# A change to a kernel

A Trainium2 kernel in raw Bass. Each change is traced through the code before it is run; then its result is given, and at the end why.

## The inputs

From the reference program:

~~~python
D_MODEL = 1024
BATCH = 1
SEQ = 256
DEPTH = 1
PLE_DIM = 256
MLA_HEADS = 8
QK_NOPE_DIM = 64
QK_ROPE_DIM = 32
V_HEAD_DIM = 64
Q_LORA_RANK = 384
KV_LORA_RANK = 256
ROPE_THETA = 10000.0
Q_BLOCK = 128
CONV_CHANNELS = 512
CONV_WIDTH = 31
MLA_WIDTH = MLA_HEADS * V_HEAD_DIM
D_MIX = MLA_WIDTH + CONV_CHANNELS
IN_PROJ_DIM = Q_LORA_RANK + KV_LORA_RANK + QK_ROPE_DIM + 2 * CONV_CHANNELS
D_FF = 2816
FFN_CONV_WIDTH = 3
NORM_EPS = 1e-6
DEPTH_2 = 2
CHUNK = 64
N_META = 16
DIFF_HEADS = 4
DIFF_HEAD_DIM = 64
DIFF_V_DIM = 2 * DIFF_HEAD_DIM
FOX_HEADS = 8
FOX_HEAD_DIM = 64
DIFF_QK_W = DIFF_HEADS * 2 * DIFF_HEAD_DIM
DIFF_V_W = DIFF_HEADS * DIFF_V_DIM
FOX_W = FOX_HEADS * FOX_HEAD_DIM
EVEN_IN_W = 2 * DIFF_QK_W + DIFF_V_W + 3 * FOX_W + FOX_HEADS
EVEN_MIX_W = DIFF_V_W + FOX_W
RET_HEADS = 4
RET_QK_DIM = D_MODEL // RET_HEADS
RET_V_DIM = 2 * RET_QK_DIM
RET_QK_W = RET_HEADS * RET_QK_DIM
RET_V_W = RET_HEADS * RET_V_DIM
RET_IN_W = 2 * RET_QK_W + 2 * RET_V_W
def setup_inputs(seed=0):
    out = dict(first_inputs(seed))
    for name, value in second_inputs(seed + 1).items():
        if name != "x":
            out[name + "_2"] = value
    return out
def setup_inputs(seed=0):
    import zlib
    import numpy as np
    out = dict(_drawn_inputs(seed))
    spreads = {}
    factors = {'g_q_a': 4.571,
     'g_kv_a': 3.035,
     'conv_b': 3.192,
     'conv_ln_b': 17.382,
     'ffn_dw_b': 8.0,
     'g_ple': 3.215,
     'diff_lambda_2': 5.55,
     'diff_subln_g_2': 35.53,
     'conv_ln_g': 2.726}
    for name, (base, spread) in spreads.items():
        noise = np.random.default_rng([zlib.crc32(name.encode()), seed]).standard_normal(out[name].shape)
        drawn = base * np.exp(spread * noise) if base else spread * noise
        out[name] = __import__('jax').numpy.asarray(drawn.astype(out[name].dtype))
    for name, factor in factors.items():
        out[name] = (out[name] * factor).astype(out[name].dtype)
    return out
~~~

## The kernel

This version passes the check below. Parts that the changes do not touch are left out, as marked.

~~~python
from contextlib import ExitStack
import numpy as np
import concourse.bass as bass
from concourse import mybir
F32 = mybir.dt.float32
F32R = mybir.dt.float32r
I32 = mybir.dt.int32
ALU = mybir.AluOpType
ACT = mybir.ActivationFunctionType
AX = mybir.AxisListType
P = 128
D = 1024
KD = D // P
N1 = 256
META = 16
N2 = N1 + META
HEADS, NOPE, ROPE, VDIM = 8, 64, 32, 64
QHEAD = NOPE + ROPE
QLORA, KVLORA = 384, 256
CONV_C, TAPS = 512, 31
# ... lines 21 to 25 left out
CHUNK = 64
# ... lines 27 to 32 left out
TOK = [(0, 80), (80, 128), (208, 64)]
SEEN = [80, 208, 272]
CH = 2048
# ... lines 36 to 40 left out
C0, P0, E0, PER = {}, {}, {}, {}
CHUNK_END = []
_p = _e = 0
for _name, _nc, _np in STAGES:
    C0[_name], P0[_name], E0[_name], PER[_name] = len(CHUNK_END), _p, _e, max(1, _nc // _np)
    _n = max(_nc, _np)
    CHUNK_END += [_e + (_n * (j + 1)) // _nc if _name != "kv" else _e + _n for j in range(_nc)]
    _p, _e = _p + _np, _e + _n
CHUNKS = len(CHUNK_END)
assert P0["even_dqk"] % 2 == P0["even_v0"] % 2 == P0["even_fqk"] % 2 == 0
# ... lines 51 to 53 left out
def starts(rows):
    at, out = 0, {}
    for name, n in rows:
        out[name] = at
        at += n
    return out, at
# ... lines 60 to 75 stand in the diff
    def up(self, by=1):
        self.n = self.n + by
        return self.n
def wait(eng, sem, value):
    if not isinstance(value, int) or value > 0:
        eng.wait_ge(sem, value)
# ... lines 82 to 89 left out
def build(nc, a, out):
    with ExitStack() as ctx:
        def sb(name, shape, dt=F32):
            return ctx.enter_context(nc.sbuf_tensor(name, shape, dt))
        def sem(name):
            return ctx.enter_context(nc.semaphore(name))
# ... lines 96 to 98 left out
        xh = sb("xh", [P, KD, N2], F32R)
        xl = sb("xl", [P, KD, N2], F32R)
# ... lines 101 to 110 left out
        lnv = sb("lnv", [P, N2])
# ... lines 112 to 118 left out
        fa = sb("fa", [P, 4, N2])
        ident = sb("ident", [P, P])
        ones = sb("ones", [P, P])
        rot = sb("rot", [QHEAD, QHEAD])
        ones_row = sb("ones_row", [8, N2])
        eps = sb("eps", [P, 3])
# ... lines 125 to 179 left out
        qs = e1("qs", [P, 16, N2], F32R)
        ks = e1("ks", [P, 16, N2], F32R)
        ql = nc.alloc_sbuf_tensor_at("ql", [P, KD, N2], F32R, offset=y_at)
        ve = e1("ve", [P, 3, 1024])
        fg = e1("fg", [8, 4, N2])
        fgs = e1("fgs", [104, N2], F32R)
        sel = e1("sel", [104, 8], F32R)
        alibi = e1("alibi", [P, 4, 3, N2])
        mask2 = e1("mask2", [P, 3, N2])
# ... lines 189 to 195 stand in the diff
        rv = r1("rv", [P, 3, RH * RV])
        rs = r1("rs", [P, 2, 3, N2])
        rsq = r1("rsq", [P, 2, N2])
        r_rstd = r1("r_rstd", [P, N2])
        decay = r1("decay", [P, 4, 3, N2])
        r2 = Arena()
# ... lines 202 to 209 left out
        ps = [ctx.enter_context(nc.psum_tensor(f"ps{b}", [P, 512], F32)) for b in range(8)]
        raw_landed = [sem("raw_landed0"), sem("raw_landed1")]
        w_hi_ready, w_lo_ready = sem("w_hi_ready"), sem("w_lo_ready")
        mm_done = sem("mm_done")
        ident_in, g_in, gates_in, rows1_in, x_in, small_in, const_in, table_in, decay_in, pos_in = sem("ident_in"), sem("g_in"), sem("gates_in"), sem("rows1_in"), sem("x_in"), sem("small_in"), sem("const_in"), sem("table_in"), sem("decay_in"), sem("pos_in")
        set_up, cols_t, cols_ready = sem("set_up"), sem("cols_t"), sem("cols_ready")
        xt_done, meta_done, meta_ready, pt_done, p_hi, p_ready = sem("xt_done"), sem("meta_done"), sem("meta_ready"), sem("pt_done"), sem("p_hi"), sem("p_ready")
        tile_ready, sq_ready, acc_ready, stat_ready, rstd_ready = sem("tile_ready"), sem("sq_ready"), sem("acc_ready"), sem("stat_ready"), sem("rstd_ready")
        mu_ready, var_ready, sub_ready, norm_ready, hn_ready, post_ready, h_ready = (sem(n) for n in ("mu_ready", "var_ready", "sub_ready", "norm_ready", "hn_ready", "post_ready", "h_ready"))
        gb_hi, raw_sub, raw_out, raw_ready = sem("gb_hi"), sem("raw_sub"), sem("raw_out"), sem("raw_ready")
        xh_ready, x_ready = sem("xh_ready"), sem("x_ready")
        dve_chain, act_chain, pool_chain = sem("dve_chain"), sem("act_chain"), sem("pool_chain")
        ang_ready, trig_ready = sem("ang_ready"), sem("trig_ready")
        g_scaled, g_sig, conv_in_ready = sem("g_scaled"), sem("g_sig"), sem("conv_in_ready")
        e_copied, e_ready, conv_step2, conv_mul = sem("e_copied"), sem("e_ready"), sem("conv_step2"), sem("conv_mul")
        conv_step, csq_ready, cstat_ready, cmu_ready, cvar_ready, crstd_ready = sem("conv_step"), sem("csq_ready"), sem("cstat_ready"), sem("cmu_ready"), sem("cvar_ready"), sem("crstd_ready")
        cn_ready, silu_ready, c_hi, c_ready = sem("cn_ready"), sem("silu_ready"), sem("c_hi"), sem("c_ready")
# ... lines 227 to 233 stand in the diff
        sel_ready, cum_ready, cum_hi, cum_lo = (sem(n) for n in ("sel_ready", "cum_ready", "cum_hi", "cum_lo"))
        lam_sum, lam_exp, lam_one, lam_done, lam_ready = (sem(n) for n in ("lam_sum", "lam_exp", "lam_one", "lam_done", "lam_ready"))
        oasq_ready, oastat, oarstd, oan, oa_hi, oa_lo, gain_ready, u_inv = (sem(n) for n in ("oasq_ready", "oastat", "oarstd", "oan", "oa_hi", "oa_lo", "gain_ready", "u_inv"))
        relu_ready = sem("relu_ready")
        rqk_ready, rv_ready, rs_done, rs_ready, ro_done, ro_ready, rsq_ready, rstat, r_rstd_ready, ron_ready = (sem(n) for n in ("rqk_ready", "rv_ready", "rs_done", "rs_ready", "ro_done", "ro_ready", "rsq_ready", "rstat", "r_rstd_ready", "ron_ready"))
        silu2_ready, y_mul, y_hi, y_ready = (sem(n) for n in ("silu2_ready", "y_mul", "y_hi", "y_ready"))
        ot_done, ot_ready, stored = sem("ot_done"), sem("ot_ready"), sem("stored")
# ... lines 241 to 244 left out
        def f32(ap):
            return ap.bitcast(F32)
# ... lines 247 to 250 left out
        ALL, LAST = slice(0, N2), slice(META, N2)
# ... lines 252 to 256 left out
        def _(sp):
# ... lines 258 to 261 left out
            def load(c, slot, first, second):
                wait(sp, w_lo_ready, 2 * (c - 1))
                for dst, src in (first, second):
                    sp.dma_start(dst, src).then_inc(raw_landed[slot], 16)
            def view(slot, kt, n):
                return raw[:, slot, 0:kt * n].rearrange("p (k n) -> p k n", k=kt)
            def rows(w, kt):
                return w.rearrange("(k p) n -> p k n", k=kt)
            def columns(c, slot, w, kt, col, n=256):
                half = (kt + 1) // 2
# ... lines 272 to 340 left out
            for n in range(4):
                half, t = n // 2, n % 2
# ... lines 343 to 347 left out
        def _(pool):
            chain = Count()
            def link(ins):
                ins.then_inc(pool_chain, 1)
                pool.wait_ge(pool_chain, chain.up())
# ... lines 353 to 417 left out
            def twice(i):
                for n in range(4):
# ... lines 420 to 429 left out
                    pool.wait_ge(q_twice, 8 * i + 2 * n + 1)
                    nc.gpsimd.tensor_copy(qs[0:64, at(s0 + 1), :], qs[64:P, at(s0 + 1), :]).then_inc(q_twice, 1)
            repeat(pool, 2, twice)
            def hidden(base, cols):
                def low(m, slot):
                    pool.wait_ge(f_hi, base + m + 1)
                    nc.gpsimd.tensor_tensor(fl[:, at(m), cols], fa[:, slot, cols], f32(fh[:, at(m), cols]), ALU.subtract).then_inc(f_ready, 1)
                def turn(i):
                    for u in range(4):
# ... lines 439 to 441 left out
                        nc.gpsimd.tensor_tensor(fa[:, u, cols], ra[:, u, cols], ra[:, u, cols], ALU.mult).then_inc(f_mul, 1)
# ... lines 443 to 450 left out
            sums(S_LN + 1, y, ALL)
            pool.wait_ge(stat_ready, S_LN + 2)
            pool.dma_start(decay[:], a["c_decay"]).then_inc(decay_in, 16)
            def y_low(i):
                for u in range(4):
                    m = 4 * i + u
                    pool.wait_ge(y_hi, m + 1)
                    nc.gpsimd.tensor_tensor(gl[:, at(m), LAST], fa[:, u, LAST], f32(gh[:, at(m), LAST]), ALU.subtract).then_inc(y_ready, 1)
            repeat(pool, 4, y_low)
            sums(S_LN + 2, y, LAST)
            hidden(FT + FT2, LAST)
            sums(S_LN + 3, y, LAST)
        @block.scalar
        def _(act):
            chain = Count()
            def link(ins):
# ... lines 467 to 480 stand in the diff
            def squares(n, k, src, cols=slice(0, N1)):
                act.wait_ge(*((e_copied, k // 2 + 1) if n == S_E else (tile_ready, TILES[n] + k + 1)))
                wait(act, acc_ready, KD * n + k - 1)
                A(sq[:, k % 2, cols], src, ACT.Square).then_inc(sq_ready, 1)
            def rms(n, width=N1):
                act.wait_ge(stat_ready, n + 1)
                nc.scalar.preload_act_table_set("natural_log_exp_and_others")
                link(A(lnv[:, 0:width], ps[4][:, 0:width], ACT.Ln, bias=eps[:, 0:1], scale=1.0 / D))
                A(rstd[:, n % 3, 0:width], lnv[:, 0:width], ACT.Exp, scale=-0.5).then_inc(rstd_ready, 1)
            def layer_stats(n, j, cols):
                w = size(cols)
                act.wait_ge(stat_ready, n + 1)
                link(A(mu[:, cols], ps[5][:, 0:w], ACT.Copy, scale=-1.0 / D))
                A(musq[:, cols], mu[:, cols], ACT.Square).then_inc(mu_ready, 1)
# ... lines 495 to 497 left out
                A(rstd[:, n % 3, cols], lnv[:, cols], ACT.Exp, scale=-0.5).then_inc(rstd_ready, 1)
            def layer_apply(j, k, cols, dst=None):
                g, b = (col1[:, at(R1AT[name] + KD * j + k)] for name in ("ln_g_2", "ln_b_2"))
                act.wait_ge(norm_ready, KD * j + k + 1)
                A(h[:, at(k), cols], y[:, at(k), cols], ACT.Identity, bias=b, scale=g).then_inc(hn_ready, 1)
                if dst is not None:
                    A(dst[:, at(k), cols], y[:, at(k), cols], ACT.Identity, bias=b, scale=g).then_inc(xh_ready, 1)
# ... lines 505 to 511 left out
            for k in range(KD):
                act.wait_ge(tile_ready, k + 1)
                A(xh[:, k, 0:N1], h[:, k, META:], ACT.Copy, scale=g_col[:, k:k + 1]).then_inc(xh_ready, 1)
# ... lines 515 to 656 left out
            for k in range(KD):
                act.wait_ge(h_ready, k + 1)
                A(xh[:, k, 0:N1], h[:, k, META:], ACT.Copy).then_inc(xh_ready, 1)
            nc.scalar.preload_act_table(ACT.Sigmoid)
            for j in range(4):
                p = P0["ple_gate"] + j
                act.wait_ge(mm_done, E0["ple_gate"] + j + 1)
                for m in range(2):
                    k = 2 * j + m
                    wait(act, h_ready, KD + k - 3 if k >= 4 else 0)
# ... lines 667 to 669 left out
                for m in range(2):
                    k = 2 * j + m
                    act.wait_ge(h_ready, KD + k + 1)
                    A(xrh[:, k, 0:N2], h[:, k, :], ACT.Copy).then_inc(xh_ready, 1)
            def qk_high(c, turn, chunk):
                act.wait_ge(mm_done, CHUNK_END[chunk])
                for m in range(2):
                    s0 = 8 * turn + 2 * (2 * (c % 2) + m)
                    for half in range(2):
                        r = slice(64 * half, 64 * half + 64)
                        ins = A((qs if c % 4 < 2 else ks)[r, s0 + half, :], ps[2 * (c % 2) + m][r, 0:N2], ACT.Copy)
                    ins.then_inc(qk_hi, 1)
            for c in range(4):
                qk_high(c, 0, C0["even_dqk"] + c)
                split_at(C0["even_dqk"] + c + 2)
            nc.scalar.preload_act_table_set("natural_log_exp_and_others")
            act.wait_ge(fz_ready, 1)
            link(A(fg[:, 1, :], fg[:, 0, :], ACT.Abs))
            link(A(fg[:, 2, :], fg[:, 1, :], ACT.Exp, scale=-1.0))
            A(fg[:, 3, :], fg[:, 2, :], ACT.Ln, bias=eps[0:8, 2:3]).then_inc(fl_ready, 1)
            act.wait_ge(cum_ready, 1)
            act.wait_ge(sel_ready, 3)
            for r0 in (0, 64):
# ... lines 693 to 699 stand in the diff
                    n, w = TOK[t][1], SEEN[t]
                    act.wait_ge(u_max, i + 1)
                    if i >= P2:
                        if i - P2 in ORDER:
                            act.wait_ge(u_t_done, ORDER[i - P2] + 1)
                        else:
                            act.wait_ge(u_pn, ORDER[i - P2 + 1] + 1)
                    A(p2[0:n, i % P2, 0:w], s2[0:n, i % 2, 0:w], ACT.Exp, bias=small[0:n, i, 1:2], scale=-1.0,
                      accum_out=small[0:n, i, 2:3]).then_inc(u_exp, 1)
                if i >= T_LAG and i - T_LAG in ORDER:
                    t, diff, hd, m = UNITS[i - T_LAG]
                    o = ORDER[i - T_LAG]
                    nq = TOK[t][1]
                    act.wait_ge(u_t_done, o + 1)
                    wait(act, u_pv, o + 1 - PT2)
                    for b in range(t + 1):
                        kn = TOK[b][1]
                        ins = A(pt2[o % PT2][0:kn, b, 0:nq], ps[6 + o % 2][0:kn, P * b:P * b + nq], ACT.Copy)
                    ins.then_inc(u_pT, 1)
                if i >= V_LAG and i - V_LAG in ORDER:
# ... lines 720 to 756 stand in the diff
                        split_at(C0[name] + per * i + q + 2)
                    if i == 0 and j < 3:
                        raw_columns(j)
                    if j < 3:
                        for k in (2 * i, 2 * i + 1):
                            act.wait_ge(tile_ready, TILES[n] + k + 1)
                            A(xrh[:, k, cols], y[:, k, cols], ACT.Copy, scale=c1("ln_g_2", KD * j + k)).then_inc(xh_ready, 1)
                    for k in (2 * i, 2 * i + 1):
                        squares(n, k, y[:, k, cols], cols)
                    split_at(C0[name] + per * i + per - 1 + 2)
            def ffn_up(name, base, j, cols):
                def turn(i):
                    for u in range(2):
# ... lines 770 to 772 left out
                        for m in range(2):
                            t = 4 * i + 2 * u + m
                            act.wait_ge(raw_ready, base - FT + (16 if j else 0) + t + 1)
                            A(ra[:, 2 * u + m, cols], rw[:, 2 * u + m, cols], ACT.Relu, bias=b_col[:, 2 * u + m:2 * u + m + 1]).then_inc(relu_ready, 1)
# ... lines 777 to 780 left out
                def high(t, slot):
                    act.wait_ge(f_mul, base + t + 1)
                    A(fh[:, at(t), cols], fa[:, slot, cols], ACT.Copy).then_inc(f_hi, 1)
# ... lines 784 to 789 left out
            for c in range(8):
# ... lines 791 to 794 left out
                for m in range(2):
                    slot = 2 * (c % 2) + m
# ... lines 797 to 805 left out
            for hd in range(RH):
                for q in range(4):
                    n = 4 * hd + q
                    act.wait_ge(ro_done, n + 1)
                    A(rqk[:, hd, q, LAST], ps[6 + n % 2][:, 0:N1], ACT.Copy).then_inc(ro_ready, 1)
                    act.wait_ge(ro_ready, n + 1)
                    wait(act, rstat, n - 1)
                    A(rsq[:, n % 2, LAST], rqk[:, hd, q, LAST], ACT.Square).then_inc(rsq_ready, 1)
                act.wait_ge(rstat, 4 * hd + 4)
                wait(act, ron_ready, hd)
                link(A(lnv[:, LAST], ps[hd % 2][:, 0:N1], ACT.Ln, bias=eps[:, 0:1], scale=1.0 / RV))
                A(r_rstd[:, LAST], lnv[:, LAST], ACT.Exp, scale=-0.5).then_inc(r_rstd_ready, 1)
            nc.scalar.preload_act_table(ACT.Silu)
            def ret_gate(i):
                for u in range(2):
                    act.wait_ge(mm_done, E0["ret_g"] + 2 * i + u + 1)
                    for m in range(2):
                        A(ra[:, 2 * u + m, LAST], ps[2 * ((P0["ret_g"] + u) % 2) + m][:, 0:N1], ACT.Silu).then_inc(silu2_ready, 1)
                    split_in("ret_g", i, 2, u)
                    for m in range(2):
                        t = 4 * i + 2 * u + m
                        act.wait_ge(y_mul, t + 1)
                        A(gh[:, at(t), LAST], fa[:, 2 * u + m, LAST], ACT.Copy).then_inc(y_hi, 1)
# ... lines 829 to 833 left out
            for k in range(KD):
                layer_apply(3, k, LAST)
        @block.vector
        def _(dve):
            V = nc.vector
            chain = Count()
# ... lines 840 to 853 stand in the diff
            def x_low(done, k, src, gain=None, dst=(xh, xl), cols=None):
                hi, lo = (v[:, at(k), cols or slice(0, src.shape[-1])] for v in dst)
                dve.wait_ge(xh_ready, done + k + 1)
                if gain is None:
                    V.tensor_tensor(lo, src, f32(hi), ALU.subtract).then_inc(x_ready, 1)
                else:
                    V.scalar_tensor_tensor(lo, src, gain, f32(hi), ALU.mult, ALU.subtract).then_inc(x_ready, 1)
            dve.wait_ge(cols_t, 1)
            V.tensor_copy(g_col[:, :], ps[0][:, 0:KD]).then_inc(cols_ready, 1)
            for k in range(KD):
# ... lines 864 to 867 left out
                if k == 5:
                    split_at(0)
# ... lines 870 to 881 left out
            V.tensor_tensor(pl[:, :, :], ps[6][:, :].rearrange("p (k n) -> p k n", k=2), f32(ph[:, :, :]), ALU.subtract).then_inc(p_ready, 1)
# ... lines 883 to 902 left out
            steps = [(m, tap) for tap in range(TAPS) for m in (0, 1)]
# ... lines 904 to 1107 left out
            def qk_low(c, turn):
                for m in range(2):
                    n = 2 * (c % 2) + m
                    s0 = 8 * turn + 2 * n
                    bank = ps[2 * (c % 2) + m]
# ... lines 1113 to 1119 left out
                    ins.then_inc(qk_ready, 1)
            def value_tiles(dst, b, j, ready):
                for t, (r0, bank, c) in enumerate([(0, b, 0), (0, b, 256), (64, b + 1, 0)]):
                    n = TOK[t][1]
                    V.tensor_copy(dst[0:n, t, at(256 * j, 256)], ps[bank][r0:r0 + n, c:c + 256]).then_inc(ready, 1)
            for c in range(4):
                qk_low(c, 0)
                split_at(C0["even_dqk"] + c + 2)
# ... lines 1128 to 1130 left out
            link(V.scalar_tensor_tensor(fg[:, 1, :], fg[:, 0, :], 0.0, fg[:, 3, :], ALU.min, ALU.subtract))
            link(V.tensor_tensor_scan(fg[:, 2, :], ones_row[:, :], fg[:, 1, :], 0.0, ALU.mult, ALU.add))
            V.tensor_scalar(fg[:, 0, :], fg[:, 2, :], -1.0 / SC2, None, ALU.mult).then_inc(cum_ready, 1)
            dve.wait_ge(cum_hi, 2)
            for r0 in (0, 64):
                V.tensor_tensor(fgs[r0 + 32:r0 + 40, :], fg[:, 0, :], f32(fgs[0:8, :]), ALU.subtract).then_inc(cum_lo, 1)
# ... lines 1137 to 1143 stand in the diff
                    n, w = TOK[t][1], SEEN[t]
                    dve.wait_ge(u_s_done, i + 1)
                    wait(dve, u_exp, i - 1)
                    mask = alibi[0:n, hd, t, 0:w] if diff else mask2[0:n, t, 0:w]
                    V.tensor_tensor_reduce(s2[0:n, i % 2, 0:w], ps[score_bank(i)][0:n, 0:w], mask, -SC2, 3.0e38,
                                           ALU.add, ALU.min, small[0:n, i, 1:2]).then_inc(u_max, 1)
                if 1 <= i <= len(UNITS):
                    u = i - 1
                    t, diff, hd, m = UNITS[u]
                    n, w = TOK[t][1], SEEN[t]
                    pu, inv = p2[0:n, u % P2, 0:w], small[0:n, u, 3:4]
                    dve.wait_ge(u_exp, u + 1)
                    link(V.reciprocal(inv, small[0:n, u, 2:3]))
                    if diff and m == 1:
                        link(V.tensor_tensor(inv, inv, neg_lam[0:n, :], ALU.mult))
                        dve.wait_ge(u_alone, ORDER[u] + 1)
# ... lines 1160 to 1197 stand in the diff
                dve.wait_ge(rstd_ready, n + 1)
            def layer_apply(n, j, k, cols):
                V.tensor_tensor(y[:, at(k), cols], y[:, at(k), cols], mu[:, cols], ALU.add).then_inc(sub_ready, 1)
                dve.wait_ge(sub_ready, KD * j + k + 1)
                V.tensor_tensor(y[:, at(k), cols], y[:, at(k), cols], rstd[:, n % 3, cols], ALU.mult).then_inc(norm_ready, 1)
            def raw_tiles(event, bank, slot, n, done, used, cols):
                w = size(cols)
                dve.wait_ge(mm_done, event)
                wait(dve, raw_ready, done)
                for m in range(2):
                    V.scalar_tensor_tensor(ta[:, m, cols], mu[:, cols], ps[bank + m][:, w:w + 1], ps[bank + m][:, 0:w], ALU.mult, ALU.add).then_inc(raw_sub, 1)
                wait(dve, *used)
                for m in range(2):
                    ins = V.tensor_copy(b_col[:, slot + m:slot + m + 1], ps[bank + m][:, w + 1:w + 2])
                ins.then_inc(raw_out, 1)
                for m in range(2):
                    dve.wait_ge(raw_sub, done + m + 1)
                    V.tensor_tensor(rw[:, slot + m, cols], ta[:, m, cols], rstd[:, n % 3, cols], ALU.mult).then_inc(raw_ready, 1)
# ... lines 1216 to 1243 left out
                    value_tiles(rv, 2 * ((P0["ret_v"] + u) % 2), 2 * i + u, rv_ready)
# ... lines 1245 to 1280 left out
            for n in range(4):
                half, t = n // 2, n % 2
# ... lines 1283 to 1285 left out
        def _(pe):
            T = nc.tensor
            rows_x, rows_q, rows_r, rows_f, rows_g = (xh, xl), (qxh, qxl), (xrh, xrl), (fh, fl), (gh, gl)
            def three(dst, w, x, first, last):
                T.matmul(dst, w[0], x[0], start=first, stop=False)
                T.matmul(dst, w[0], x[1], start=False, stop=False)
                return T.matmul(dst, w[1], x[0], start=False, stop=last)
            def tile(slot, at0, n):
                return whi[:, slot, at0:at0 + n], wlo[:, slot, at0:at0 + n]
            def product(c, slot, outs, x, at_x, cols, kt=KD, k0=0, first=True, last=True, ready=None, order=None):
                order = order or range(kt)
                halves = 0
                for n, k in enumerate(order):
                    half = 1 if (k + 1) * cols <= CH // 2 else 2
                    if half > halves:
                        pe.wait_ge(w_lo_ready, 2 * c + half)
                        halves = half
# ... lines 1303 to 1456 left out
            T.matmul(ps[6][:, 0:1], ones[0:1, :], lam_s[:, 4:5], start=True, stop=True).then_inc(lam_done, 1)
            outputs("mix_out", 2, TOK1, rows_x, mixed, tile_ready, lambda j: TILES[S_MIX] + 2 * j + 2 if not isinstance(j, int) or j >= 0 else 0)
            pe.wait_ge(p_ready, 1)
            pe.wait_ge(w_lo_ready, 2 * (C0["ple"] + 1))
            for j in range(4):
# ... lines 1462 to 1466 left out
                ins.then_inc(mm_done, 1)
# ... lines 1468 to 1470 left out
            outputs("gate_up", FT // 2, TOK1, rows_x, x_from(X_FFN), gv_scaled, lambda j: j + 1, behind=lambda: stat(S_PRE))
            pe.wait_ge(gv_scaled, FT)
            kts = (8, 8, 6)
            for j in range(4):
                pe.wait_ge(tile_ready, TILES[S_FFN] + 2 * j - 2)
                for q, kt in enumerate(kts):
                    c = C0["down"] + 3 * j + q
                    product(c, c % 2, pair("down", j, N1), rows_f, TOK1, 256, kt=kt, k0=8 * q, first=q == 0, last=q == 2,
                            ready=f_from(0) if j == 0 else None).then_inc(mm_done, 1)
                if j == 1:
                    stat(S_E)
# ... lines 1482 to 1521 stand in the diff
                    ins.then_inc(u_t_done, 1)
                if i >= V_LAG and i - V_LAG in ORDER:
# ... lines 1524 to 1546 stand in the diff
            pe.wait_ge(qk_ready, 8)
# ... lines 1548 to 1574 stand in the diff
                        ready=even_mix if j == 0 else None).then_inc(mm_done, 1)
            def raw(cols):
                return slice(cols.start, N2 + 2)
            def mlp(j, layer, x0, raw0, hidden0, cols):
                outputs(f"ffn_up{layer}", FT2 // 4, raw(cols), rows_r, x_from(x0), raw_out,
                        lambda t: raw0 + t + 1 if not isinstance(t, int) or t >= 0 else 0, behind=lambda: stat(S_LN + j, cols))
                pe.wait_ge(raw_out, raw0 + FT2 // 2)
                outputs_deep(f"ffn_down{layer}", S_LN + j + 1, cols, rows_f, FT2, f_from(hidden0))
            mlp(0, 0, X_LN0, 0, FT, ALL)
            raw_from = lambda j: FT2 // 2 + j + 1
            outputs("ret_qk", 2, raw(LAST), rows_r, x_from(X_LN1), raw_out, raw_from, behind=lambda: stat(S_LN + 1, ALL))
            outputs("ret_qk", 2, raw(ALL), rows_r, None, raw_out, raw_from, first=4)
            pe.wait_ge(raw_out, FT2 // 2 + 8)
            pe.wait_ge(x_ready, X_RET + KD)
# ... lines 1589 to 1596 stand in the diff
            pe.wait_ge(rv_ready, 24)
            pe.wait_ge(rqk_ready, 16)
            def ret_scores(hd):
                for st in range(3):
                    u = 3 * hd + st
                    t0, sn = TOK[st]
                    wait(pe, rs_ready, u - 1)
                    tq = max(t0, META)
                    for kt in range(2):
                        ins = T.matmul(ps[4 + u % 2][0:sn, tq:N2], rqk[:, hd, 2 + kt, t0:t0 + sn], rqk[:, hd, kt, tq:N2], start=kt == 0, stop=kt == 1)
                    ins.then_inc(rs_done, 1)
            def ret_stat(n):
                hd = n // 4
                pe.wait_ge(rsq_ready, n + 1)
                wait(pe, r_rstd_ready, hd - 1)
                T.matmul(ps[hd % 2][:, 0:N1], ones[:, :], rsq[:, n % 2, LAST], start=n % 4 == 0, stop=n % 4 == 3).then_inc(rstat, 1)
            ret_scores(0)
            for hd in range(RH):
# ... lines 1615 to 1617 left out
                for q in range(4):
                    n = 4 * hd + q
                    wait(pe, ro_ready, n - 1)
# ... lines 1621 to 1644 left out
def constants():
    c = {"c_ident": np.eye(P)}
    rot = np.zeros((QHEAD, QHEAD))
    half = ROPE // 2
# ... lines 1649 to 1655 left out
    chunk = (pos + CHUNK - META) // CHUNK
    mask2, alibi, decay = np.zeros((P, 3, N2)), np.zeros((P, 4, 3, N2)), np.zeros((P, 4, 3, N2))
    for t, (q0, n) in enumerate(TOK):
# ... lines 1659 to 1661 left out
        for hd in range(4):
# ... lines 1663 to 1680 left out
~~~

## The check

Each version is built for the chip and then run in the instruction-level simulator with its race detector on. The run must end, and the outputs must be finite and agree with the reference within bounds. A version can fail by a data race, a semaphore race, a deadlock, NaN or inf, wrong values, a read of memory that it has not written, or a refusal by the build. The simulator fills memory that was never written with NaN and refuses most reads of bytes that still belong to an earlier tile.

## Change 1, to the kernel above

~~~diff
--- before.py
+++ after.py
@@ -60,16 +60,19 @@
 R1AT, R1N = starts(ROWS1)
 R2AT, R2N = starts(ROWS2)
 UNITS = [(t, True, h, m) for t in (2, 1, 0) for h in range(4) for m in range(2)] + \
-        [(t, False, h, 0) for t in (2, 1, 0) for h in range(8)]
+        [(t, False, h, 0) for h0 in (0, 4) for t in (2, 1, 0) for h in range(h0, h0 + 4)]
 OUTS = [i for i, (t, d, h, m) in enumerate(UNITS) if not d or m == 1]
 ORDER = {i: n for n, i in enumerate(OUTS)}
 T_LAG, V_LAG = 4, 5
-LOW_LAG = 1
+P2, PT2 = 4, 3
 DIFF = 24
-NORM = DIFF + V_LAG
-P2, PT2 = 4, 3
+WITH = [range(4 * c, 4 * c + 4) for c in range(6)] + [range(24, 29), range(29, 36)]
+ALONE = WITH[-1].stop
+EVAC_AT, HI_AT, LO_AT = 0, (1, 2), (1, 2)
+LEAD = 2
+NORM = ALONE
 def score_bank(i):
-    return 4 + i % 2 if i < DIFF else (4, 5, 0)[i % 3]
+    return 4 + i % 2 if i < ALONE else (4, 5, 0, 2)[i % 4]
 class Count:
     def __init__(self, n=0):
         self.n = n
@@ -189,7 +192,7 @@
         s2, p2, oa = ta, ra, rw
         pt2 = [mem.rearrange("p (k n) -> p k n", k=3) for mem in
                (e_mem[:, 4 * N2:4 * N2 + 3 * P], e_mem[:, 4 * N2 + 3 * P:4 * N2 + 6 * P], sq[:, :, :].rearrange("p k n -> p (k n)")[:, 0:3 * P])]
-        oasq = fa
+        oasq, of = fa, y
         r1 = Arena()
         rqk = r1("rqk", [P, RH, 4, N2])
         r2_at = r1.at
@@ -227,7 +230,7 @@
         qkv_ready, sq6_ready, lstat_ready, lrstd_ready, ln_ready, krot_done, krope_ready = sem("qkv_ready"), sem("sq6_ready"), sem("lstat_ready"), sem("lrstd_ready"), sem("ln_ready"), sem("krot_done"), sem("krope_ready")
         q_ready, qrot_done, qrope_ready, k_ready, v_ready = sem("q_ready"), sem("qrot_done"), sem("qrope_ready"), sem("k_ready"), sem("v_ready")
         s_done, max_ready, bias_ready, p_exp, pn_ready, t_done, pT_ready, pv_done, o_hi, o_ready = (sem(n) for n in ("s_done", "max_ready", "bias_ready", "p_exp", "pn_ready", "t_done", "pT_ready", "pv_done", "o_hi", "o_ready"))
-        u_s_done, u_max, u_exp, u_alone, u_pn, u_t_done, u_pT, u_pv, u_ohi, u_o = (sem(n) for n in ("u_s_done", "u_max", "u_exp", "u_alone", "u_pn", "u_t_done", "u_pT", "u_pv", "u_ohi", "u_o"))
+        u_s_done, u_max, u_exp, u_alone, u_pn, u_t_done, u_pT, u_pv, u_out, u_fhi, u_flo = (sem(n) for n in ("u_s_done", "u_max", "u_exp", "u_alone", "u_pn", "u_t_done", "u_pT", "u_pv", "u_out", "u_fhi", "u_flo"))
         gv_scaled, t0_ready, t1_ready, taps_ready, ge_ready, f_mul, f_hi, f_ready = (sem(n) for n in ("gv_scaled", "t0_ready", "t1_ready", "taps_ready", "ge_ready", "f_mul", "f_hi", "f_ready"))
         sig_ready = sem("sig_ready")
         qk_hi, q_twice, qk_ready, ve_ready, fb_done, fz_ready, fl_ready = (sem(n) for n in ("qk_hi", "q_twice", "qk_ready", "ve_ready", "fb_done", "fz_ready", "fl_ready"))
@@ -467,14 +470,14 @@
                 ins.then_inc(act_chain, 1)
                 act.wait_ge(act_chain, chain.up())
             A = nc.scalar.activation
-            def split_hi(slot, use, used):
+            def split_hi(slot, use, used, halves=(0, 1)):
                 act.wait_ge(raw_landed[slot], 32 * (use + 1))
                 wait(act, mm_done, used)
-                for s in range(2):
+                for s in halves:
                     A(whi[:, slot, s * 1024:s * 1024 + 1024], raw[:, slot, s * 1024:s * 1024 + 1024], ACT.Copy).then_inc(w_hi_ready, 1)
-            def split_at(c):
+            def split_at(c, halves=(0, 1)):
                 if c < CHUNKS:
-                    split_hi(c % 2, c // 2, CHUNK_END[c - 2] if c >= 2 else 0)
+                    split_hi(c % 2, c // 2, CHUNK_END[c - 2] if c >= 2 else 0, halves)
             def split_in(name, i, per, k):
                 c = C0[name] + 2 + k
                 split_hi(c % 2, c // 2 + per // 2 * i, CHUNK_END[c - 2] + per * i)
@@ -693,7 +696,7 @@
                 A(fgs[r0:r0 + 8, :], fg[:, 0, :], ACT.Copy).then_inc(cum_hi, 1)
             def even_unit(i):
                 diff_norm(i - NORM)
-                if i == DIFF + 4:
+                if i == ALONE + 4:
                     split_at(C0["even_out"] + 1)
                 if i < len(UNITS):
                     t, diff, hd, m = UNITS[i]
@@ -720,37 +723,40 @@
                     t, diff, hd, m = UNITS[i - V_LAG]
                     o = ORDER[i - V_LAG]
                     q0, nq = TOK[t]
-                    if diff:
-                        act.wait_ge(u_pv, o + 1)
-                        A(oa[:, hd, q0:q0 + nq], ps[6 + o % 2][:, 3 * P:3 * P + nq], ACT.Copy).then_inc(u_ohi, 1)
-                    elif hd % 2 == 1:
-                        g = 12 + (o - 12) // 2
-                        act.wait_ge(u_pv, o + 1)
-                        A(xh[:, 4 + hd // 2, q0:q0 + nq], ps[2 + g % 2][:, 0:nq], ACT.Copy).then_inc(u_ohi, 1)
+                    r = slice(0, P) if diff else slice(64 * (hd % 2), 64 * (hd % 2) + 64)
+                    act.wait_ge(u_pv, o + 1)
+                    A((oa if diff else of)[r, hd if diff else hd // 2, q0:q0 + nq], ps[6 + o % 2][r, 3 * P:3 * P + nq], ACT.Copy).then_inc(u_out, 1)
+                if i == ALONE + 2:
+                    forget_high(0)
+            def forget_high(j):
+                act.wait_ge(u_out, 24 + 12 * j)
+                for k in (2 * j, 2 * j + 1):
+                    A(xh[:, 4 + k, :], of[:, k, :], ACT.Copy).then_inc(u_fhi, 1)
             def diff_norm(n):
-                if n in (0, 2, 4, 6):
-                    hd = n // 2
-                    act.wait_ge(u_ohi, 12)
-                    A(oasq[:, hd, :], oa[:, hd, :], ACT.Square).then_inc(oasq_ready, 1)
-                if n - 2 in (0, 2, 4, 6):
-                    hd = (n - 2) // 2
+                if 0 <= n < 4:
+                    act.wait_ge(u_out, 12)
+                    A(oasq[:, n, :], oa[:, n, :], ACT.Square).then_inc(oasq_ready, 1)
+                if 0 <= n - 2 < 4:
+                    hd = n - 2
                     act.wait_ge(oastat, hd + 1)
                     wait(act, oarstd, hd)
-                    link(A(lnv[:, :], ps[1][:, 0:N2], ACT.Ln, bias=eps[:, 0:1], scale=1.0 / P))
+                    link(A(lnv[:, :], ps[(1, 3)[hd % 2]][:, 0:N2], ACT.Ln, bias=eps[:, 0:1], scale=1.0 / P))
                     A(oasq[:, hd, :], lnv[:, :], ACT.Exp, scale=-0.5).then_inc(oarstd, 1)
-                if n - 5 in (0, 2, 4, 6):
-                    hd = (n - 5) // 2
+                if 0 <= n - 4 < 4:
+                    hd = n - 4
                     act.wait_ge(oan, hd + 1)
                     A(xh[:, hd, :], oa[:, hd, :], ACT.Copy).then_inc(oa_hi, 1)
             for c in range(8):
-                for i in range(3 * c, 3 * c + 3):
+                for k, i in enumerate(WITH[c]):
                     even_unit(i)
-                if 2 <= c < 6:
-                    qk_high(c + 2, 1, C0["even_v0"] + c)
-                if c < 7:
-                    split_at(C0["even_v0"] + c + 2)
-            for i in range(DIFF, len(UNITS) + V_LAG):
+                    if c >= 1 and k == EVAC_AT and 2 <= c - 1 < 6:
+                        qk_high(c + 1, 1, C0["even_v0"] + c - 1)
+                    for half in range(2):
+                        if c >= 1 and k == HI_AT[half]:
+                            split_at(C0["even_v0"] + c + 1, (half,))
+            for i in range(ALONE, len(UNITS) + V_LAG):
                 even_unit(i)
+            forget_high(1)
             def residual(n, name, per, j, cols):
                 for i in range(4):
                     for q in range(per - 1):
@@ -840,14 +846,14 @@
             def link(ins):
                 ins.then_inc(dve_chain, 1)
                 dve.wait_ge(dve_chain, chain.up())
-            def split_lo(c, slot):
-                for s in range(2):
+            def split_lo(c, slot, halves=(0, 1)):
+                for s in halves:
                     dve.wait_ge(w_hi_ready, 2 * c + s + 1)
                     V.tensor_tensor(wlo[:, slot, s * 1024:s * 1024 + 1024], raw[:, slot, s * 1024:s * 1024 + 1024],
                                     f32(whi[:, slot, s * 1024:s * 1024 + 1024]), ALU.subtract).then_inc(w_lo_ready, 1)
-            def split_at(c):
+            def split_at(c, halves=(0, 1)):
                 if c < CHUNKS:
-                    split_lo(c, c % 2)
+                    split_lo(c, c % 2, halves)
             def split_in(name, i, per, k):
                 c = C0[name] + 2 + k
                 split_lo(c + per * i, c % 2)
@@ -1137,7 +1143,7 @@
             dve.wait_ge(table_in, 32)
             def even_unit(i):
                 diff_norm(i - NORM)
-                if i == DIFF + 4:
+                if i == ALONE + 4:
                     split_at(C0["even_out"] + 1)
                 if i < len(UNITS):
                     t, diff, hd, m = UNITS[i]
@@ -1160,38 +1166,42 @@
                         V.scalar_tensor_tensor(pu, pu, inv, p2[0:n, (u - 1) % P2, 0:w], ALU.mult, ALU.add).then_inc(u_pn, 1)
                     else:
                         V.tensor_scalar(pu, pu, inv, None, ALU.mult).then_inc(u_alone if diff else u_pn, 1)
-                if i >= V_LAG + LOW_LAG:
-                    t, diff, hd, m = UNITS[i - V_LAG - LOW_LAG]
-                    if not diff and hd % 2 == 1:
-                        g = 12 + (ORDER[i - V_LAG - LOW_LAG] - 12) // 2
-                        q0, nq = TOK[t]
-                        dve.wait_ge(u_ohi, g + 1)
-                        V.tensor_tensor(xl[:, 4 + hd // 2, q0:q0 + nq], ps[2 + g % 2][:, 0:nq], f32(xh[:, 4 + hd // 2, q0:q0 + nq]),
-                                        ALU.subtract).then_inc(u_o, 1)
+                if i == ALONE + 3:
+                    forget_low(0)
+            def forget_low(j):
+                for k in (2 * j, 2 * j + 1):
+                    dve.wait_ge(u_fhi, k + 1)
+                    V.tensor_tensor(xl[:, 4 + k, :], of[:, k, :], f32(xh[:, 4 + k, :]), ALU.subtract).then_inc(u_flo, 1)
             sub_gain = small[:, 63, 0:1]
             V.tensor_scalar(sub_gain, c2("diff_subln_g_2", 0), 1.0 - LAM_INIT, None, ALU.mult).then_inc(gain_ready, 1)
             def diff_norm(n):
-                if n - 3 in (0, 2, 4, 6):
-                    hd = (n - 3) // 2
+                if 0 <= n - 3 < 4:
+                    hd = n - 3
                     dve.wait_ge(gain_ready, 1)
                     dve.wait_ge(oarstd, hd + 1)
                     V.scalar_tensor_tensor(oa[:, hd, :], oa[:, hd, :], sub_gain, oasq[:, hd, :], ALU.mult, ALU.mult).then_inc(oan, 1)
-                if n - 6 in (0, 2, 4, 6):
-                    hd = (n - 6) // 2
+                if 0 <= n - 5 < 4:
+                    hd = n - 5
                     dve.wait_ge(oa_hi, hd + 1)
                     V.tensor_tensor(xl[:, hd, :], oa[:, hd, :], f32(xh[:, hd, :]), ALU.subtract).then_inc(oa_lo, 1)
-            for c in range(8):
-                for i in range(3 * c, 3 * c + 3):
-                    even_unit(i)
+            def evacuate(c):
                 if 2 <= c < 6:
                     qk_low(c + 2, 1)
                 else:
                     dve.wait_ge(mm_done, CHUNK_END[C0["even_v0"] + c])
                     value_tiles(ve, 2 * (c % 2), c if c < 2 else c - 4, ve_ready)
-                if c < 7:
-                    split_at(C0["even_v0"] + c + 2)
-            for i in range(DIFF, len(UNITS) + V_LAG + LOW_LAG):
+            for c in range(8):
+                for k, i in enumerate(WITH[c]):
+                    even_unit(i)
+                    if c >= 1 and k == EVAC_AT:
+                        evacuate(c - 1)
+                    for half in range(2):
+                        if c >= 1 and k == LO_AT[half]:
+                            split_at(C0["even_v0"] + c + 1, (half,))
+            evacuate(7)
+            for i in range(ALONE, len(UNITS) + V_LAG):
                 even_unit(i)
+            forget_low(1)
             def layer_var(n, j, cols):
                 dve.wait_ge(mu_ready, j + 1)
                 V.scalar_tensor_tensor(var[:, cols], ps[4][:, 0:size(cols)], 1.0 / D, musq[:, cols], ALU.mult, ALU.subtract).then_inc(var_ready, 1)
@@ -1482,40 +1492,53 @@
             stat(S_FFN)
             outputs("ple_gate", 2, TOK1, rows_x, x_from(X_PLE), sig_ready, lambda j: 2 * j + 2)
             outputs("even_dqk", 2, ALL, rows_r, x_from(X_B), qk_ready, lambda j: 2 * j + 2)
-            def value_products(slot, b, x):
-                for q0, bank, c in ((0, b, 0), (TOK[1][0], b, 256), (N2 - P, b + 1, 0)):
+            def value_products(c, slot, b, x):
+                for q0, bank, c0 in ((0, b, 0), (TOK[1][0], b, 256), (N2 - P, b + 1, 0)):
                     for k in range(KD):
-                        ins = three(ps[bank][:, c:c + 256], [v[:, k, q0:q0 + P] for v in x], tile(slot, 256 * k, 256), k == 0, k == KD - 1)
-                    yield ins
+                        if q0 == 0 and k % 4 == 0:
+                            pe.wait_ge(w_lo_ready, 2 * c + 1 + k // 4)
+                        yield three(ps[bank][:, c0:c0 + 256], [v[:, k, q0:q0 + P] for v in x], tile(slot, 256 * k, 256), k == 0, k == KD - 1)
+            def qk_products(c, slot, b, x):
+                for k in range(KD):
+                    if k % 4 == 0:
+                        pe.wait_ge(w_lo_ready, 2 * c + 1 + k // 4)
+                    for m in range(2):
+                        yield three(ps[b + m][:, 0:N2], tile(slot, 256 * k + P * m, P), [v[:, k, ALL] for v in x], k == 0, k == KD - 1)
             pe.wait_ge(gates_in, 32)
             for k in range(KD):
                 ins = T.matmul(ps[7][0:8, 0:N2], wf[:, k, :], h[:, k, :], start=k == 0, stop=k == KD - 1)
             ins.then_inc(fb_done, 1)
-            def even_unit(i):
+            def scores(i):
+                t, diff, hd, m = UNITS[i]
+                (q0, n), w = TOK[t], SEEN[t]
                 if i == DIFF:
                     pe.wait_ge(qk_ready, 16)
                     pe.wait_ge(q_twice, 16)
-                if i == DIFF + 2:
+                    pe.wait_ge(cum_lo, 2)
+                if i == ALONE + 2:
                     pe.wait_ge(ve_ready, 12)
-                if i < len(UNITS):
-                    t, diff, hd, m = UNITS[i]
-                    (q0, n), w = TOK[t], SEEN[t]
-                    wait(pe, u_max, i - 1 if i < DIFF + 2 else i - 2)
-                    s = ps[score_bank(i)][0:n, 0:w]
-                    unit = 2 * hd + m if diff else 8 + hd
-                    r = slice(64 * (unit % 2), 64 * (unit % 2) + 64)
-                    T.matmul(s, qs[:, unit, q0:q0 + n], ks[:, unit, 0:w], start=True, stop=False)
-                    ins = T.matmul(s, ql[r, unit // 2, q0:q0 + n], ks[r, unit, 0:w], start=False, stop=diff)
-                    if not diff:
-                        pe.wait_ge(cum_lo, 2)
-                        rows = slice(r.start, r.start + 40)
-                        ins = T.matmul(s, sel[rows, hd:hd + 1].broadcast_to([40, n]), fgs[rows, 0:w], start=False, stop=True)
-                    ins.then_inc(u_s_done, 1)
+                wait(pe, u_max, i - 1 if i < ALONE + 2 else i - 3)
+                s = ps[score_bank(i)][0:n, 0:w]
+                unit = 2 * hd + m if diff else 8 + hd
+                r = slice(64 * (unit % 2), 64 * (unit % 2) + 64)
+                T.matmul(s, qs[:, unit, q0:q0 + n], ks[:, unit, 0:w], start=True, stop=False)
+                ins = T.matmul(s, ql[r, unit // 2, q0:q0 + n], ks[r, unit, 0:w], start=False, stop=diff)
+                if not diff:
+                    rows = slice(r.start, r.start + 40)
+                    ins = T.matmul(s, sel[rows, hd:hd + 1].broadcast_to([40, n]), fgs[rows, 0:w], start=False, stop=True)
+                ins.then_inc(u_s_done, 1)
+            def even_unit(i):
+                ahead = 0 if i < ALONE else LEAD
+                if i == ALONE:
+                    for lead in range(LEAD):
+                        scores(i + lead)
+                if i + ahead < len(UNITS):
+                    scores(i + ahead)
                 if i >= T_LAG and i - T_LAG in ORDER:
                     t, o = UNITS[i - T_LAG][0], ORDER[i - T_LAG]
                     nq = TOK[t][1]
                     pe.wait_ge(u_pn, o + 1)
-                    wait(pe, u_ohi if o < 14 else u_pT, o - 1)
+                    wait(pe, u_out, o - 1)
                     for b in range(t + 1):
                         k0, kn = TOK[b]
                         ins = T.transpose(ps[6 + o % 2][0:kn, P * b:P * b + nq], p2[0:nq, (i - T_LAG) % P2, k0:k0 + kn], ident[0:nq, 0:nq])
@@ -1524,23 +1547,23 @@
                     t, diff, hd, m = UNITS[i - V_LAG]
                     o, nq = ORDER[i - V_LAG], TOK[UNITS[i - V_LAG][0]][1]
                     pe.wait_ge(u_pT, o + 1)
+                    if o in VALUES:
+                        pe.wait_ge(ve_ready, VALUES[o])
                     if diff:
-                        dst, v0, vn = ps[6 + o % 2][:, 3 * P:3 * P + nq], P * hd, P
-                        if o == 0:
-                            pe.wait_ge(ve_ready, 6)
+                        r, v0, vn = slice(0, P), P * hd, P
                     else:
-                        g, v0, vn = 12 + (o - 12) // 2, 512 + 64 * hd, 64
-                        dst = ps[2 + g % 2][64 * (hd % 2):64 * (hd % 2) + 64, 0:nq]
-                        wait(pe, u_o, g - 13)
+                        r, v0, vn = slice(64 * (hd % 2), 64 * (hd % 2) + 64), 512 + 64 * hd, 64
+                    dst = ps[6 + o % 2][r, 3 * P:3 * P + nq]
                     for b in range(t + 1):
                         kn = TOK[b][1]
                         ins = T.matmul(dst, ve[0:kn, b, v0:v0 + vn], pt2[o % PT2][0:kn, b, 0:nq], start=b == 0, stop=b == t)
                     ins.then_inc(u_pv, 1)
-                n = i - NORM - 1
-                if n in (0, 2, 4, 6):
-                    pe.wait_ge(oasq_ready, n // 2 + 1)
-                    wait(pe, oarstd, n // 2)
-                    T.matmul(ps[1][:, 0:N2], ones[:, :], oasq[:, n // 2, :], start=True, stop=True).then_inc(oastat, 1)
+                hd = i - NORM - 1
+                if 0 <= hd < 4:
+                    pe.wait_ge(oasq_ready, hd + 1)
+                    wait(pe, oarstd, hd - 1)
+                    T.matmul(ps[(1, 3)[hd % 2]][:, 0:N2], ones[:, :], oasq[:, hd, :], start=True, stop=True).then_inc(oastat, 1)
+            VALUES = {0: 3, 2: 6, 12: 9, 24: 12}
             freed = [(qk_ready, 6), (qk_ready, 8), (ve_ready, 3), (ve_ready, 6), (qk_ready, 10), (qk_ready, 12), (qk_ready, 14), (qk_ready, 16)]
             pe.wait_ge(fz_ready, 1)
             pe.wait_ge(q_twice, 8)
@@ -1548,27 +1571,19 @@
             for c in range(8):
                 chunk = C0["even_v0"] + c
                 pe.wait_ge(*freed[c])
-                if 2 <= c < 6:
-                    for k in range(KD):
-                        pe.wait_ge(w_lo_ready, 2 * chunk + 1 + k // 4)
-                        for m in range(2):
-                            ins = three(ps[2 * (c % 2) + m][:, 0:N2], tile(chunk % 2, 256 * k + P * m, P), [v[:, k, ALL] for v in rows_r], k == 0, k == KD - 1)
-                        if k == KD - 1:
-                            ins.then_inc(mm_done, 1)
-                        if k in (2, 5, 7):
-                            even_unit(3 * c + (2, 5, 7).index(k))
-                else:
-                    pe.wait_ge(w_lo_ready, 2 * (chunk + 1))
-                    for t, ins in enumerate(value_products(chunk % 2, 2 * (c % 2), rows_r)):
-                        if t == 2:
-                            ins.then_inc(mm_done, 1)
-                        even_unit(3 * c + t)
-            for i in range(DIFF, len(UNITS) + V_LAG):
+                steps, products = (2 * KD, qk_products) if 2 <= c < 6 else (3 * KD, value_products)
+                for n, ins in enumerate(products(chunk, chunk % 2, 2 * (c % 2), rows_r)):
+                    if n + 1 == steps:
+                        ins.then_inc(mm_done, 1)
+                    for k, i in enumerate(WITH[c]):
+                        if n + 1 == steps * (k + 1) // len(WITH[c]):
+                            even_unit(i)
+            for i in range(ALONE, len(UNITS) + V_LAG):
                 even_unit(i)
             pe.wait_ge(u_max, len(UNITS))
             pe.wait_ge(oarstd, 4)
             def even_mix(k):
-                pe.wait_ge(oa_lo, k + 1) if k < 4 else pe.wait_ge(u_o, 12)
+                pe.wait_ge(oa_lo, k + 1) if k < 4 else pe.wait_ge(u_flo, k - 3)
             for j in range(4):
                 wait(pe, tile_ready, TILES[S_LN] + 2 * (j - 1) if j >= 2 else 0)
                 product(C0["even_out"] + j, (C0["even_out"] + j) % 2, pair("even_out", j, N2), rows_x, ALL, 256,
@@ -1589,8 +1604,7 @@
             def ret_values(i):
                 for u in range(2):
                     wait(pe, rv_ready, 3 * (2 * i + u - 1))
-                    pe.wait_ge(w_lo_ready, 2 * (C0["ret_v"] + 2 * i + u + 1))
-                    for ins in value_products((C0["ret_v"] + u) % 2, 2 * ((P0["ret_v"] + u) % 2), rows_x):
+                    for ins in value_products(C0["ret_v"] + 2 * i + u, (C0["ret_v"] + u) % 2, 2 * ((P0["ret_v"] + u) % 2), rows_x):
                         pass
                     ins.then_inc(mm_done, 1)
             repeat(pe, 4, ret_values)
~~~

### Trace

1. The diff, hunk by hunk.
- Tables: forget units are reordered (heads 0-3, then 4-7). `WITH` gives each chunk its units, `ALONE` = 36, and score banks become 4,5,0,2 from unit 36 on.
- `of = y` is a new alias; `u_ohi`/`u_o` become `u_out`, `u_fhi`, `u_flo`.
- ACT and DVE: `split_hi`/`split_lo`/`split_at` take halves.
- ACT `even_unit`: every output goes to `oa` or `of` from banks 6/7 at column 384. `forget_high` is added, and `diff_norm` alternates banks 1 and 3.
- ACT chunk loop: units come from `WITH[c]`, with evacuation of chunk c-1 after the first unit.
- DVE: `forget_low` and `evacuate` are added, with the same loop order.
- PE: product generators yield per step, `scores` is split out, `VALUES` sets the ve waits, and units are interleaved by step count.
- PE `even_mix` waits `u_flo`; `ret_values` uses the new generator.

2. Tables. There are 24 diff units (0..23) and 24 forget units (24..47). `WITH` is 0-3, 4-7, ..., 20-23, then 24-28 for c=6 and 29-35 for c=7. `OUTS` holds 12 diff outputs plus 24 forget outputs, 36 in all. So `u_out` 24 covers forget heads 0-3 and 36 covers all, which matches `24 + 12 * j`.

3. Score banks: can a score overwrite one not yet reduced? For i<38 the previous user of the bank is i-2, and `u_max >= i-1` covers it: unit 36 follows 34 on bank 4, and 37 follows 35 on bank 5. Unit 38 is the first on bank 0 and 39 the first on bank 2; `if i == ALONE + 2: pe.wait_ge(ve_ready, 12)` waits for both value chunks to be evacuated. Unit 40 follows 36 and needs 37 = i-3. The banks hold.

4. Statistics banks 1 and 3. The first write is at i=37. By then PE has passed `scores(38)` inside `even_unit(36)`, so `ve_ready` 12 was met, which clears both banks. Head 2 reuses bank 1 after `oarstd` 1, which follows the Ln read. This is ordered.

5. Splits. The dqk loop reaches `C0["even_dqk"] + 5`, which is v0+1 with four dqk chunks. At c=1 the new loop calls `split_at(C0["even_v0"] + 2)`, half 0 at k=1 and half 1 at k=2; c=7 reaches v0+8. No chunk is skipped, and the increments stay two per chunk, as PE's `2 * c + 1 + k // 4` expects.

6. Chunk boundaries, first trips. `freed[2]` needs `ve_ready` 3, from `evacuate(0)`, which DVE runs at c=1 after unit 4. PE scores unit 4 within chunk 1 (step 24*1//4 = 6) without needing that evacuation, so DVE gets past. PV for o=0 (unit 1) comes at i=6 and wants `ve_ready` 3; DVE's work at unit 4 has no dependence on i=6. For o=2 (unit 5) PV is at i=10 in c=2 and wants 6, supplied after DVE's unit 8. These close.

7. Middle trips. `qk_low` increments `qk_ready` inside `for m in range(2)`, two per call, so the four turn-0 calls give 8, as `pe.wait_ge(qk_ready, 8)` agrees. `evacuate(2)` at c=3 makes 10, `evacuate(3)` at c=4 makes 12, and `evacuate(4)` at c=5 makes 14. `freed[4]`=10, `freed[5]`=12 and `freed[6]`=14 are each met: chunk 6 can begin.

8. Chunk 6: who brings `qk_ready` to 16? Only `qk_low(7, 1)`, called as `evacuate(5)`. DVE's loop reads `even_unit(i)` first and then `if c >= 1 and k == EVAC_AT: evacuate(c - 1)`. At c=6, k=0, i is 24, so `evacuate(5)` stands after `even_unit(24)` in DVE's program.

9. What does DVE's `even_unit(24)` wait for? `diff_norm(24-36)` does nothing, and 24 is not ALONE+4. Next comes `dve.wait_ge(u_s_done, i + 1)`, which is 25. Each `scores` call increments `u_s_done` once, so value 25 needs PE's `scores(24)`.

10. What does PE's `scores(24)` wait for? In chunk 6, steps = 24 and five units; after step 24*1//5 = 4, PE calls `even_unit(24)`. Since 24 < ALONE, `ahead` is 0 and `scores(24)` runs. With `DIFF` = 24 it begins `pe.wait_ge(qk_ready, 16)`, before any matmul of the unit. At that point the counter stands at 14.

11. Could another engine lift it? ACT calls `qk_high(7, 1, ...)` also after its own `even_unit(24)`, which holds `act.wait_ge(u_max, 25)`; `u_max` 25 comes from DVE's reduction behind the blocked wait. So even the high half is not written, and `qk_hi` stays short. The printed Pool code increments `q_twice`, not `qk_ready`. Lines 1113 to 1119 of `qk_low` are left out, but the printed targets 8, 10, 12, 14, 16 fit two increments per call.

12. Can DVE overtake its own wait? The Trainium skill's VectorE and ScalarE queues are strict FIFO, and each engine follows one instruction stream, so the later `qk_low` cannot start. PE's reorder reaches only LDWEIGHTS, so its semaphore wait cannot be skipped either. The cycle is: DVE waits for PE's score of unit 24, PE waits for `qk_ready` 16, and that increment lies later in DVE's program. Before the change unit 24 came after the whole chunk loop, when all evacuations had been issued; moving it into chunk 6 removed that order.

13. Remaining places. `u_out` replaces `u_ohi`/`u_pT` before a transpose: waiting `u_out >= o-1` covers output o-2 on the same bank. PV of o=12 is at i=29, with `ve_ready` 9 from `evacuate(6)` after DVE's unit 29; PE issues `scores(29)` earlier in the same call, so that one would not block. For `of`, ACT copies only the 64 rows of each head half, and 24 outputs fill k=0,1 over 272 columns (64+128+80), so `forget_high(0)` would read written bytes.

14. Weighing. The cycle at unit 24 is met on every schedule, since it depends only on program order and counts. Nothing found earlier fails first. Unless an unseen line raises `qk_ready`, the kernel should stop with PE, DVE and ACT waiting on one another in chunk 6: a deadlock.

Verdict before the run: it deadlocks (chance of passing: 4 in 100).

### Result

The version deadlocked.

~~~text
DeadlockException: Deadlock detected!
simulate(): machine quiescent with 5 timeline(s) still parked — deadlock:
  Core 0: DVE waits for PE, PE waits for DVE.
  The program has branches, so an instruction said to be still to come may never run.
  Core 0: DVE is stuck at I-5063 (EventSemaphore, just before kernel.py:1154): u_s_done (Sem186) is 24 and must be >= 25. PE I-9102 (Matmult, kernel.py:1528) would add 1, but comes 4 instructions after I-9098, where PE is stuck; 23 more instructions would add to it.
  Core 0: PE is stuck at I-9098 (EventSemaphore, just before kernel.py:1524): qk_ready (Sem208) is 14 and must be >= 16. DVE I-5074 (TensorTensor, kernel.py:1125) would add 1, but comes 8 instructions after I-5063, where DVE is stuck; 1 more instruction would add to it.
  Core 0: ACT is stuck at I-2589 (EventSemaphore, just before kernel.py:710): u_max (Sem187) is 24 and must be >= 25. DVE I-12906 (ISA, kernel.py:1154) would add 1, but comes 2 instructions after I-5063, where DVE is stuck; 23 more instructions would add to it.
  Core 0: PL is stuck at I-1160 (EventSemaphore, just before kernel.py:368): sq_ready (Sem125) is 40 and must be >= 41. ACT I-2886 (Activation, kernel.py:487) would add 1, but comes 194 instructions after I-2589, where ACT is stuck; 31 more instructions would add to it.
  Core 0: SP is stuck at I-318 (DMACopy, kernel.py:268): w_lo_ready (Sem103) is 128 and must be >= 130. DVE I-5086 (TensorTensor, kernel.py:852) would add 1, but comes 16 instructions after I-5063, where DVE is stuck; 137 more instructions would add to it.
~~~

## Trying a fix

Steps 8 to 12 found it: DVE's u_s_done 25 and PE's qk_ready 16 (at 14) are that cycle. Evacuation must precede the unit on ACT and DVE. The same slip: `forget_high(0)` waits u_out 24 at unit 38, where ACT has reached 22; unit 40 completes it.

~~~diff
--- before.py
+++ after.py
@@ -727,5 +727,5 @@
                     act.wait_ge(u_pv, o + 1)
                     A((oa if diff else of)[r, hd if diff else hd // 2, q0:q0 + nq], ps[6 + o % 2][r, 3 * P:3 * P + nq], ACT.Copy).then_inc(u_out, 1)
-                if i == ALONE + 2:
+                if i == ALONE + 4:
                     forget_high(0)
             def forget_high(j):
@@ -749,7 +749,7 @@
             for c in range(8):
                 for k, i in enumerate(WITH[c]):
-                    even_unit(i)
                     if c >= 1 and k == EVAC_AT and 2 <= c - 1 < 6:
                         qk_high(c + 1, 1, C0["even_v0"] + c - 1)
+                    even_unit(i)
                     for half in range(2):
                         if c >= 1 and k == HI_AT[half]:
@@ -1167,5 +1167,5 @@
                     else:
                         V.tensor_scalar(pu, pu, inv, None, ALU.mult).then_inc(u_alone if diff else u_pn, 1)
-                if i == ALONE + 3:
+                if i == ALONE + 5:
                     forget_low(0)
             def forget_low(j):
@@ -1193,7 +1193,7 @@
             for c in range(8):
                 for k, i in enumerate(WITH[c]):
-                    even_unit(i)
                     if c >= 1 and k == EVAC_AT:
                         evacuate(c - 1)
+                    even_unit(i)
                     for half in range(2):
                         if c >= 1 and k == LO_AT[half]:
~~~

Evacuation of chunk c-1 now needs only that chunk's mm_done, which PE issues before the chunk's last unit, so qk_ready reaches 16 before DVE asks for unit 24. At unit 40 ACT's own copy of unit 35 brings u_out to 24, and DVE follows at 41. The alias of `of` with y, whose memory ql likely shares, is a risk; scores of the diff units are over by then. Left-out waits in `qk_low` and Pool remain the main doubt. Chance of passing: 85 in 100.

The patched version passed the check.

The patched version passed, which confirms both edits together; neither was tested alone, and it was not run on a chip. It cures the fault. It gives up running a chunk's first unit ahead of the evacuation. "needs only that chunk's mm_done" is unproven for `qk_low`: its waits are left out, and that forecast guessed. `scores(24)` still waits for `qk_ready` 16, though units 24 to 35 use slots 8 to 11, whose last `qk_low` call brings that counter to 14.

## Why change 1 failed

The deciding rule is program order in the code: each engine runs its own stream, so an increment placed after a wait cannot satisfy that wait, nor a wait of another engine that has to pass first. Before the change the whole chunk loop, with every evacuation, stood ahead of unit 24. For the second fault, a counter that one engine alone raises cannot pass the increments it has already issued. The Trainium skill names unsatisfiable semaphore waits as a cause of hangs, so a chip would hang too.

The trace in hindsight. The forecast was right. Steps 8 to 12 decided it.

The last sentence of step 13 is false. "24 outputs fill k=0,1" counts the 12 diff outputs, which go to `oa`; 12 forget outputs fill those rows of `of`. It also says "`forget_high(0)` would read written bytes", yet in the failing version that call could never pass its wait: it stood at `ALONE + 2`, before ACT issued the outputs of units 34 and 35. The run of the failing version stopped before reaching this second deadlock. The patched version moves the call to `ALONE + 4`, which is 40.

Step 11 leaned partly on left-out lines, and the message settles the count: PE's `qk_ready` stands at 14.

To carry over. When units are moved earlier among chunks, check for each wait inside a moved unit whether the engine that brings the count issues that increment before any wait of its own that depends, directly or through another engine, on the work behind the moved wait. For a wait on a counter that the waiting engine alone raises, count the increments it has issued by that trip.
